# A change to a kernel

A Trainium2 kernel in raw Bass. Each change is traced through the code before it is run; then its result is given, and at the end why.

## The inputs

From the reference program:

~~~python
D_MODEL = 1024
BATCH = 1
SEQ = 1024
DEPTH = 1
N_MEM = 256
ATTN_HEADS = 8
ATTN_KV_HEADS = 2
ATTN_HEAD_DIM = 64
ATTN_WIDTH = ATTN_HEADS * ATTN_HEAD_DIM
ATTN_KV_WIDTH = ATTN_KV_HEADS * ATTN_HEAD_DIM
WINDOW = 128
BLOCK = 128
RET_HEADS = 4
RET_HEAD_DIM = 128
RET_WIDTH = RET_HEADS * RET_HEAD_DIM
RET_CHUNK = 128
MIX_WIDTH = ATTN_WIDTH + RET_WIDTH
IN_COLS = ATTN_WIDTH + 2 * ATTN_KV_WIDTH + 4 * RET_WIDTH
XA_HEADS = 4
XA_HEAD_DIM = D_MODEL // XA_HEADS
D_FF = -(-(8 * D_MODEL) // (3 * 256)) * 256
ROPE_THETA = 10000.0
EPS = 1e-6
kernel_name = "hybrid_swa_retention_memxattn_block"
_drawn_inputs = setup_inputs
def setup_inputs(seed: int = 0) -> dict:
    key = jax.random.key(seed)
    ks = jax.random.split(key, 24)
    f32 = jnp.float32
    def w(k, shape, fan_in):
        return jax.random.normal(k, shape, f32) * (fan_in ** -0.5)
    def gain(k, n):
        return 1.0 + 0.05 * jax.random.normal(k, (DEPTH, n), f32)
    base = 1.0 - jnp.exp2(-5.0 - jnp.arange(RET_HEADS, dtype=f32))
    base_logit = jnp.log(base / (1.0 - base))
    return {
        "x": jax.random.normal(ks[0], (BATCH, SEQ, D_MODEL), f32),
        "mem": jax.random.normal(ks[1], (BATCH, N_MEM, D_MODEL), f32),
        "norm_mix_pre": gain(ks[2], D_MODEL),
        "norm_mix_post": gain(ks[3], D_MODEL),
        "w_in": w(ks[4], (DEPTH, D_MODEL, IN_COLS), D_MODEL),
        "attn_sink": 0.5 * jax.random.normal(ks[5], (DEPTH, ATTN_HEADS), f32),
        "attn_out_norm": gain(ks[6], ATTN_WIDTH),
        "ret_decay_fwd": base_logit[None] + 0.1 * jax.random.normal(ks[7], (DEPTH, RET_HEADS), f32),
        "ret_decay_bwd": base_logit[None] + 0.1 * jax.random.normal(ks[8], (DEPTH, RET_HEADS), f32),
        "ret_gn": gain(ks[9], RET_WIDTH),
        "w_out": w(ks[10], (DEPTH, MIX_WIDTH, D_MODEL), MIX_WIDTH),
        "norm_xa_pre": gain(ks[11], D_MODEL),
        "norm_xa_post": gain(ks[12], D_MODEL),
        "norm_mem": gain(ks[13], D_MODEL),
        "xa_wq": w(ks[14], (DEPTH, D_MODEL, D_MODEL), D_MODEL),
        "xa_wkv": w(ks[15], (DEPTH, D_MODEL, 2 * D_MODEL), D_MODEL),
        "xa_wo": w(ks[16], (DEPTH, D_MODEL, D_MODEL), D_MODEL),
        "norm_ffn_pre": gain(ks[17], D_MODEL),
        "norm_ffn_post": gain(ks[18], D_MODEL),
        "ffn_w_gu": w(ks[19], (DEPTH, D_MODEL, 2 * D_FF), D_MODEL),
        "ffn_w_down": w(ks[20], (DEPTH, D_FF, D_MODEL), D_FF),
    }
def setup_inputs(seed=0):
    import zlib
    import numpy as np
    out = dict(_drawn_inputs(seed))
    spreads = {}
    factors = {'attn_sink': 8.0, 'ret_gn': 2.868}
    for name, (base, spread) in spreads.items():
        noise = np.random.default_rng([zlib.crc32(name.encode()), seed]).standard_normal(out[name].shape)
        drawn = base * np.exp(spread * noise) if base else spread * noise
        out[name] = __import__('jax').numpy.asarray(drawn.astype(out[name].dtype))
    for name, factor in factors.items():
        out[name] = (out[name] * factor).astype(out[name].dtype)
    return out
~~~

## The kernel

This version passes the check below. Parts that the changes do not touch are left out, as marked.

~~~python
from contextlib import ExitStack
import concourse.bass as bass
from concourse import mybir
import numpy as np
F32 = mybir.dt.float32
F32R = mybir.dt.float32r
ALU = mybir.AluOpType
ACT = mybir.ActivationFunctionType
AX = mybir.AxisListType
P = 128
D = 1024
S = 1024
NT = S // P
NK = D // P
# ... lines 15 to 25 left out
C_RK, C_RV, C_RG = C_RQ + RH * RD, C_RQ + 2 * RH * RD, C_RQ + 3 * RH * RD
IN_COLS = C_RG + RH * RD
ZW = 352
PLAIN = ((0, ZW), (ZW, C_RQ), (C_RQ, C_RK), (C_RK, C_RV))
NP = len(PLAIN)
A_SCALE = AD ** -0.5
R_SCALE = RD ** -0.5
X_SCALE = XD ** -0.5
RING = 4
NC = DFF // P
NG = NC // 2
U_Z = 0
U_ZS = U_Z + NP * NK
U_O = U_ZS + 7 * RING
U_KV = U_O + 2 * NK
U_Q = U_KV + 4 * NK
U_XO = U_Q + 7 * RING
U_F = U_XO + 4 * NK
TURNED = dict(x=0, qk=16, c=42, mem=58, h2=62, k=78, h3=82)
ACT_EV = dict(x=0, z=8, qk=40, c=53, o=69, h2=77, kv=93, k=101, q=105, xo=121)
DVE_EV = dict(x=0, qk=16, c=29, mem=45, h2=49, h3=65, end=81)
TILES = dict(z=0, oa=28, o=35, kv=49, q=53, xo=53)
TURNED_K = TURNED["h2"] + 8
ROPE_A = 9 * NT
ROPE_RQ = ROPE_A + 5 * NT
ROPE_R = ROPE_RQ + 5 * NT
PROD = 7
UNITS = PROD * NG
I_H2, I_H3, I_END = 18, 34, 50
SEQ_H3 = [(kind, 4 * half + t) for half in range(2) for kind, t in (
    ("post", 0), ("post", 1), ("pre", 0), ("post", 2), ("pre", 1), ("post", 3), ("pre", 2), ("pre", 3))]
SEQ_H2 = [("post", 0), ("post", 1), ("pre", 0), ("post", 2), ("pre", 1), ("post", 3), ("post", 4), ("pre", 2),
          ("post", 5), ("post", 6), ("pre", 3), ("post", 7), ("pre", 4), ("pre", 5), ("pre", 6), ("pre", 7)]
def c_prod(c, n=0):
    return 8 + PROD * (c - 1) + n if c else n
def c_weights(c, n=0):
    return 4 + PROD * (c - 1) + n if c else n
def c_sums(c, n=0):
    return 4 * (c - 1) + n
def c_copies(c, n=0):
    return 2 + 5 * (c - 1) + n if c else n
def c_joins(c, n=0):
    return 2 + 5 * (c - 1) + n if c else n
def turn_bank(n):
    if n < TURNED["qk"]:
        return 4 + n % 4
    if n < TURNED["mem"]:
        return (n - (TURNED["c"] if n >= TURNED["c"] else 0)) % 8
    if n < TURNED["h2"]:
        return n - TURNED["mem"]
    return 4 + (n - (TURNED["h3"] if n >= TURNED["h3"] else TURNED["h2"] if n >= TURNED["h2"] else TURNED["mem"])) % 4
def kv_seen(c, t):
    return ACT_EV["h2"] + 6 * c + t + 1 + (4 if c >= 2 else 0)
def h2_turned(t):
# ... lines 80 to 85 stand in the diff
def kv_lows(n):
    return n // RING - 3
def kv_beside(n):
    return NK + RING <= n < 2 * NK
def H2_HI(t):
    return ACT_EV["h2"] + 6 * (t // 2) + 2 + 2 * (t % 2) + (4 if t >= 4 else 0)
def width(n):
    return (min(n + 2, NT) - max(n - 1, 0)) * P
def host_constants():
    def rope(d):
        inv = np.float32(10000.0) ** (-np.arange(0, d, 2, dtype=np.float32) / np.float32(d))
        ang = np.arange(S, dtype=np.float32)[:, None] * inv.astype(np.float32)[None, :]
        t = np.stack([np.cos(ang.astype(np.float64)), np.sin(ang.astype(np.float64))]).astype(np.float32)
        return t.reshape(2, NT, P, d // 2).transpose(2, 0, 1, 3).reshape(P, -1)
    i = np.arange(P, dtype=np.float32)
    diff = i[None, :] - i[:, None]
    off = (np.arange(3 * P)[None, :] - P) - np.arange(P)[:, None]
    band = np.where(np.abs(off) <= P, 0.0, MASKED).astype(np.float32)
    decay = np.concatenate([np.maximum(diff, 0), np.maximum(-diff, 0),
                            np.broadcast_to(np.concatenate([i + 1, P - i]), (P, 2 * P))], 1).astype(np.float32)
    jv = np.repeat(np.stack([P - 1 - i, i], 1), RH, axis=1).astype(np.float32)
    return {
        "rope_tables": np.ascontiguousarray(np.concatenate([rope(AD), rope(RD)], 1)),
        "band": np.ascontiguousarray(band),
        "decay_powers": np.ascontiguousarray(decay),
        "value_powers": np.ascontiguousarray(jv),
        "identity": np.eye(P, dtype=np.float32),
    }
def build(nc, x, mem, norm_mix_pre, norm_mix_post, w_in, attn_sink, attn_out_norm, ret_decay_fwd,
          ret_decay_bwd, ret_gn, w_out, norm_xa_pre, norm_xa_post, norm_mem, xa_wq, xa_wkv, xa_wo,
          norm_ffn_pre, norm_ffn_post, ffn_w_gu, ffn_w_down, rope_tables, band_mask, decay_powers,
          value_powers, identity, out):
    with ExitStack() as ctx:
        def sb(name, shape, dt=F32):
            return ctx.enter_context(nc.sbuf_tensor(name, shape, dt))
        def sem(name):
            return ctx.enter_context(nc.semaphore(name))
        def overlay(*layouts):
            made = {}
            for n, layout in enumerate(layouts):
                with ExitStack() as inner:
                    use = ctx if n == len(layouts) - 1 else inner
                    for name, shape, dt in layout:
                        made[name] = use.enter_context(nc.sbuf_tensor(name, shape, dt))
            return made
        ident = sb("ident", [P, P])
        R = overlay(
            [("raw_a", [P, 4, 512], F32), ("wz", [P, 1, 2, 512], F32R), ("gate", [P, 2, 512], F32),
             ("t_sum", [P, 4, 512], F32)],
            [("right_a", [P, 2, 2, 512], F32R), ("scratch", [P, D], F32), ("free_3", [P, D], F32),
             ("left_a", [P, 2, 2, 512], F32R)],
            [("raw", [P, RING, 512], F32), ("w_hi", [P, RING, 512], F32R), ("w_lo", [P, RING, 512], F32R)],
        )
        raw, w_hi, w_lo, raw_a, wz, gate, t_sum, right_a, scratch, left_a = (
# ... lines 140 to 248 left out
        w_split = sem("w_split")
        kv_low = sem("kv_low")
        first_odd = sem("first_odd")
# ... lines 252 to 305 left out
        part_out = sem("part_out")
        part_in = sem("part_in")
        x_sc = sem("x_sc")
        x_mx = sem("x_mx")
        x_exp = sem("x_exp")
        x_nrm = sem("x_nrm")
        x_tr = sem("x_tr")
        x_pa = sem("x_pa")
        x_pd = sem("x_pd")
        x_pv = sem("x_pv")
        x_hi = sem("x_hi")
        x_lo = sem("x_lo")
        xo_rounded = sem("xo_rounded")
        xo_sq = sem("xo_sq")
        xo_ms = sem("xo_ms")
        xo_gain = sem("xo_gain")
        h_turned = sem("h_turned")
        h_act = sem("h_act")
        h_dve = sem("h_dve")
        t_rows = sem("t_rows")
        t_rows4 = sem("t_rows4")
        t_turned = sem("t_turned")
        t_high = sem("t_high")
        t_low = sem("t_low")
        x1_saved = [sem("x1_saved_0"), sem("x1_saved_1")]
        g_in = [[sem(f"g_in{i}{j}") for j in range(4)] for i in range(2)]
        g_hi = sem("g_hi")
        g_lo = sem("g_lo")
        g_sum = sem("g_sum")
        g_prod = sem("g_prod")
        c_act = sem("c_act")
        c_dve = sem("c_dve")
        f_sum = sem("f_sum")
        f_saved = [sem(f"f_saved{i}") for i in range(PROD)]
        f_in = [sem(f"f_in{i}") for i in range(4)]
        d_in = {n: sem(f"d_in_{n}") for n in ("11a", "11b", "11c", "11d", "12", "21a", "21b", "22")}
        left_hi = sem("left_hi")
        left_lo = sem("left_lo")
        right_hi = sem("right_hi")
        right_lo = sem("right_lo")
        d_sum = sem("d_sum")
        d_second = sem("d_second")
        d_t4 = sem("d_t4")
        d_prod = sem("d_prod")
        d_bank = sem("d_bank")
        e_act = sem("e_act")
        e_dve = sem("e_dve")
        half_sq = sem("half_sq")
        half_in = sem("half_in")
        x1_back = [sem(f"x1_back{i}") for i in range(3)]
        stored = sem("stored")
        first_sq = sem("first_sq")
        first_in = sem("first_in")
# ... lines 359 to 365 stand in the diff
        z_done, z_copied, z_joined, zt_summed, zt_high, zt_low = t_turned, t_high, left_hi, right_hi, xo_rounded, h_act
        T_TURNED, T_HIGH, LEFT_HI, RIGHT_HI, XO_ROUNDED, H_ACT = 21, 12, 20, 24, 8, 8
        vm_low, VM_LOW = part_in, NT
        win_v = w_in[0].rearrange("(k p) m -> k p m", p=P)
        wout_v = w_out[0].rearrange("(k p) m -> k p m", p=P)
        wkv_v = xa_wkv[0].rearrange("(k p) m -> k p m", p=P)
        wq_v = xa_wq[0].rearrange("(k p) m -> k p m", p=P)
        wo_v = xa_wo[0].rearrange("(k p) m -> k p m", p=P)
        wgu_v = ffn_w_gu[0].rearrange("(h k p) (two f) -> two h p k f", h=2, p=P, two=2)
        wd_v = ffn_w_down[0].rearrange("(g two p) m -> two p g m", two=2, p=P)
        f_rows = nc.dram_tensor("f_rows", [PROD, NG, P, 512], F32).ap()
        x1_rows = nc.dram_tensor("x1_rows", [NT, P, D], F32).ap()
        x1_mid = nc.dram_tensor("x1_mid", [NT, P, D], F32).ap()
        w_sums = nc.dram_tensor("w_sums", [len(WEIGHT_SUMS), RING, P, 512], F32).ap()
        z_sums = nc.dram_tensor("z_sums", [len(WEIGHT_SUMS), RING, P, 512], F32).ap()
        x_v = x[0].rearrange("(t p) d -> t p d", p=P)
        out_v = out[0].rearrange("(t p) d -> t p d", p=P)
        def rows(v, lo=0, hi=None):
            return v[0:1, :].partition_broadcast(P) if hi is None else v[0:1, lo:hi].partition_broadcast(P)
        def bank(b, n=512):
            return ps[:, b, 0:n]
        def first_raw(k):
            return raw[:, k, 0:ZW] if k < RING else z[:, k - RING, 2 * D:2 * D + ZW]
        def first_split(k):
            hi, lo = (w_hi3, w_lo3) if k < RING else (w_hi, w_lo)
            return hi[:, k % RING, 0:ZW], lo[:, k % RING, 0:ZW]
        def sum_stage(r, b):
            c = C_RK + 256 * (r % 2)
            return z[:, 2 * b:2 * b + 2, c:c + 256]
        LOWER_Z, UPPER_Z = slice(0, 512), slice(512, 1024)
        COLS_HI, COLS_LO = slice(C_RV, C_RG), slice(C_RG, IN_COLS)
        def z_weights(n):
            kind, k = PRODUCTS_Q[n // RING], n % RING
            if kind in WEIGHT_SUMS:
                return z_sums[WEIGHT_SUMS.index(kind), k]
            i, j = int(kind[0]) - 1, int(kind[1]) - 1
            return win_v[RING * j + k, :, C_RV + i * 512:C_RV + (i + 1) * 512]
        def z_tokens(kind, k):
            if kind in ("S1", "S2"):
                t = 4 + k if kind == "S1" else k
                return z_r[:, t, COLS_HI], z_r[:, t, COLS_LO]
            kk, c = {"11": (k, LOWER_Z), "12": (4 + k, LOWER_Z), "S4": (4 + k, UPPER_Z), "S3": (k, LOWER_Z),
                     "22": (4 + k, LOWER_Z)}[kind]
            return t_hi[:, kk, c], t_lo[:, kk, c]
        def z_tok_sum(i, h):
            k, kk = slice(2 * h, 2 * h + 2), slice(4 + 2 * h, 6 + 2 * h)
            b11, b12 = (t_hi[:, k, LOWER_Z], t_lo[:, k, LOWER_Z]), (t_hi[:, k, UPPER_Z], t_lo[:, k, UPPER_Z])
            b21, b22 = (t_hi[:, kk, LOWER_Z], t_lo[:, kk, LOWER_Z]), (t_hi[:, kk, UPPER_Z], t_lo[:, kk, UPPER_Z])
            t1, t2 = (z_r[:, kk, COLS_HI], z_r[:, kk, COLS_LO]), (z_r[:, k, COLS_HI], z_r[:, k, COLS_LO])
            dst, a, b = ((t1, b12, b11), (t2, b22, t1), (b11, t2, b11), (b21, b21, t2))[i]
            raw_hi, raw_lo = ((z[:, kk, COLS_HI], z[:, kk, COLS_LO]), (z[:, k, COLS_HI], z[:, k, COLS_LO]),
                              (t_hi_f[:, k, LOWER_Z], t_lo_f[:, k, LOWER_Z]),
                              (t_hi_f[:, kk, LOWER_Z], t_lo_f[:, kk, LOWER_Z]))[i]
# ... lines 419 to 464 left out
        def sum_home(n):
            kind, m = n // 4, n % 4
            high, low = tok_sums[(2, 1, 3, 4)[kind]]
            c = slice(m * P, (m + 1) * P)
            return high[:, :, c], low[:, :, c]
# ... lines 470 to 522 left out
        def _(sp):
            def load(u, k, dst, src):
                sp.wait_ge(w_split, u + (k - RING + 1))
# ... lines 526 to 531 left out
            for k in range(RING):
                sp.dma_start(first_raw(k), win_v[k, :, 0:ZW]).then_inc(w_loaded[k], 16)
            sp.dma_start(z[:, 1, 0:D], x_v[1]).then_inc(x_in[1], 16)
            for k in range(RING, NK):
                sp.dma_start(first_raw(k), win_v[k, :, 0:ZW]).then_inc(w_first[k % RING], 16)
            for t in range(2, NT):
                sp.dma_start(z[:, t, 0:D], x_v[t]).then_inc(x_in[t], 16)
            def sums_load(r):
                if r >= 2:
                    sp.wait_ge(sums_out[r % 2], SUMS_OUT + 64 * (r // 2))
# ... lines 542 to 545 left out
            def sums_store(r):
                sp.wait_ge(summed_w, SUMMED_W + 4 * (r + 1))
# ... lines 548 to 550 left out
            for u in range(NK, NP * NK):
# ... lines 552 to 554 left out
                if u % 2:
                    i = (u - NK) // 2
                    if i == 1:
                        sp.wait_ge(w_split, NK)
# ... lines 559 to 563 left out
            for i in range(2):
                sp.wait_ge(sums_out[i], SUMS_OUT + 64 * SUM_ROUNDS // 2)
# ... lines 566 to 594 left out
            def chunk_in(c):
                for b in (GATE_LO, GATE_HI, UP_LO, UP_HI) if c == 0 else (GATE_LO, UP_LO, GATE_HI, UP_HI):
                    if c == 0:
                        sp.wait_ge(w_split, U_F - RING + b + 1)
# ... lines 599 to 651 left out
            for u in range(4):
                left_in(u)
            sp.wait_ge(g_prod, c_prod(NC - 1, 3))
            down_in("11a", wd_11[:, 0:2, :], 0, 0, 2, 0)
            down_in("11b", wd_11[:, 2:4, :], 0, 2, 4, 0)
            down_in("11c", wd_11[:, 4:8, :], 0, 4, 8, 0)
            sp.wait_ge(g_prod, c_prod(NC - 1, 4))
            down_in("11d", wd_11[:, 8:NG, :], 0, 8, NG, 0)
            products_out(NC - 1)
            sp.wait_ge(g_prod, c_prod(NC))
            pieces = [("12", 0), ("12", 2), ("21", 0), ("12", 4), ("21", 2), ("12", 6), ("21", 4), ("12", 8), ("21", 6),
                      ("12", 10), ("21", 8), ("21", 10), ("22", 0), ("22", 2), ("22", 4), ("22", 6), ("22", 8), ("22", 10)]
            for n, (name, g) in enumerate(pieces):
                left_in(4 + n)
                g1 = min(g + 2, NG)
                if name == "12":
                    down_in("12", wd_rest[:, g:g1, :], 0, g, g1, 512)
                elif name == "21":
                    down_in("21a" if g < 6 else "21b", wd_rest[:, NG + g:NG + g1, :], 1, g, g1, 0)
                elif g < NG - 1:
                    down_in("22", wd_rest[:, 2 * NG + g:2 * NG + g1, :], 1, g, g1, 512)
                else:
                    down_in("22", wd_11[:, NG:NG + 1, :], 1, g, g1, 512)
            for u in range(2 * NG, UNITS):
                left_in(u)
                if u == 5 * NG + 3:
                    sp.wait_ge(d_t4, NG)
                    sp.wait_ge(x1_saved[0], 64)
                    sp.wait_ge(x1_saved[1], 64)
                    sp.dma_start(x1_8[:, :, :], x1_mid[0:4].rearrange("t p d -> p t d")).then_inc(x1_back[0], 16)
                    sp.dma_start(x1_7[:, :, :], x1_mid[4:6].rearrange("t p d -> p t d")).then_inc(x1_back[1], 16)
                    sp.dma_start(x1_6[:, :, :], x1_mid[6:8].rearrange("t p d -> p t d")).then_inc(x1_back[2], 16)
            for t in range(NT - 1):
                sp.wait_ge(out_ready, t + 1)
                sp.dma_start(out_v[tile_at(t)], x1_end(t)).then_inc(stored, 16)
            for half in range(2):
                c = slice(half * 512, (half + 1) * 512)
                sp.wait_ge(out_ready, NT + half)
                sp.dma_start(out_v[tile_at(NT - 1)][:, c], x1_end(NT - 1)[:, c]).then_inc(stored, 16)
            sp.wait_ge(stored, 16 * (NT + 1))
        @block.gpsimd
        def _(pool):
            def split(u, u0, k, width, loads=None, hi=w_hi, lo=w_lo, used=None):
                s = k % RING
                w_used_up = u + (k - RING + 1) if used is None else used
                n = 16 * ((u0 + k) // RING)
                pool.wait_ge(w_loaded[s], n if loads is None else loads * 16 + n)
                pool.wait_ge(w_used, w_used_up)
                nc.gpsimd.tensor_tensor(hi[:, s, 0:width], raw[:, s, 0:width],
                                        zero[:, 0:1].broadcast_to([P, width]), ALU.add).then_inc(w_rounded, 1)
                pool.wait_ge(w_rounded, u + (k + 1 - (4 * NK if u0 >= U_Q else 0) - (RING if u0 > U_O else 0)))
                nc.gpsimd.tensor_tensor(lo[:, s, 0:width], raw[:, s, 0:width], hi[:, s, 0:width].bitcast(F32),
                                        ALU.subtract).then_inc(w_split, 1)
            pool.wait_ge(set_up, 1)
# ... lines 706 to 714 stand in the diff
                if step == 0:
                    pool.wait_ge(sums_in[r % 2], SUMS_IN + 64 * (r // 2 + 1))
                    nc.gpsimd.tensor_tensor(a21, a21, a22, ALU.add).then_inc(summed_w, 1)
                elif step == 1:
                    pool.wait_ge(summed_w, done + 1)
                    nc.gpsimd.tensor_tensor(a11, a21, a11, ALU.subtract).then_inc(summed_w, 1)
                elif step == 2:
                    pool.wait_ge(summed_w, done + 2)
                    nc.gpsimd.tensor_tensor(a12, a12, a11, ALU.subtract).then_inc(summed_w, 1)
                else:
                    nc.gpsimd.tensor_tensor(a22, a22, a11, ALU.subtract).then_inc(summed_w, 1)
            def z_low(u, width):
                k = u % RING
                pool.wait_ge(w_rounded, u + 1)
                nc.gpsimd.tensor_tensor(w_lo[:, k, 0:width], raw[:, k, 0:width], w_hi[:, k, 0:width].bitcast(F32),
                                        ALU.subtract).then_inc(w_split, 1)
            for u in range(NK, NP * NK):
                c0, c1 = PLAIN[u // NK]
                z_low(U_Z + u, c1 - c0)
                r = (u - NK) // 2 - 1
                if 0 <= r < SUM_ROUNDS:
                    weight_sums(r, u % 2 * 2)
                    weight_sums(r, u % 2 * 2 + 1)
            for n in range(7 * RING):
                z_low(U_ZS + n, 512)
            pool.wait_ge(dk_v, 12)
            pool.wait_ge(sc_ready, NT * AH)
            for h in range(RH):
                pool.wait_ge(r_st, 2 * (h + 1))
                for f in range(2):
                    nc.gpsimd.tensor_tensor(qdec[f][:, h, :].rearrange("p (n i) -> p n i", n=NT),
                                            rqT[:, h, :].rearrange("p (n i) -> p n i", n=NT),
                                            qtab[:, h, f, :].unsqueeze(1).broadcast_to([P, NT, P]),
                                            ALU.mult).then_inc(r_qd, 1)
                if h == 1:
                    pool.wait_ge(gb_in, 32)
                    for t in range(NT):
                        pool.wait_ge(gate_on, t + 1)
                        g = z[:, t, C_RG:C_RG + RH * RD]
                        nc.gpsimd.tensor_tensor(g, g, gain_b[:, 512:1024], ALU.mult).then_inc(gated, 1)
            for k in range(RING):
                split(U_O, U_O, k, 512)
            def low_part(k):
                pool.wait_ge(o_rounded, k - RING + 1)
                nc.gpsimd.tensor_tensor(w_lo[:, k % RING, :], raw[:, k % RING, :], w_hi[:, k % RING, :].bitcast(F32),
                                        ALU.subtract).then_inc(w_split, 1)
            def mix(t):
                pool.wait_ge(r_n, 1 + RH * (t + 1))
                v = z[:, t, C_RQ:C_RQ + RH * RD]
                nc.gpsimd.tensor_tensor(v, v, z[:, t, C_RG:C_RG + RH * RD], ALU.mult).then_inc(mixed, 1)
            low_part(4)
            low_part(5)
            for t in range(5):
                mix(t)
# ... lines 769 to 772 left out
            def output_units(u0):
                pool.wait_ge(turned, TURNED["mem"])
                for k in range(RING):
                    split(u0 + NK, u0 + NK, k, 512, hi=w_hi2, lo=w_lo2, used=u0 + RING)
# ... lines 777 to 779 left out
            def mem_low(n):
# ... lines 781 to 784 left out
                hi, lo = memory_slots(n)
                nc.gpsimd.tensor_tensor(lo[:, k, :], raw[:, k, :], hi[:, k, :].bitcast(F32),
                                        ALU.subtract).then_inc(w_split, 2 if n and kv_on_dve(n - 1) else 1)
            for k in range(NK):
                pool.wait_ge(w_rounded, U_KV - RING + k + 1)
                nc.gpsimd.tensor_tensor(t_lo[:, k, 0:512], raw[:, k % RING, :], t_hi[:, k, 0:512].bitcast(F32),
                                        ALU.subtract).then_inc(w_split, 1)
# ... lines 792 to 794 left out
            for n in range(7 * RING):
                k = n % RING
                pool.wait_ge(q_rounded, Q_ROUNDED + n + 1)
                nc.gpsimd.tensor_tensor(w_lo[:, k, :], raw[:, k, :], w_hi[:, k, :].bitcast(F32),
                                        ALU.subtract).then_inc(w_split, 1)
            def xo_low(n):
                hi, lo = (w_hi2, w_lo2) if 3 * NK <= n < 3 * NK + RING else (w_hi, w_lo)
                pool.wait_ge(xo_rounded, XO_ROUNDED + n + 1)
                nc.gpsimd.tensor_tensor(lo[:, n % RING, :], raw[:, n % RING, :], hi[:, n % RING, :].bitcast(F32),
                                        ALU.subtract).then_inc(w_split, 1)
# ... lines 805 to 822 left out
            def weight_low(c, j):
                src = {0: raw_block(c, GATE_LO), 1: raw_block(c, GATE_HI), 2: weight_sum[2], 3: weight_sum[1],
                       4: weight_sum[3], 5: weight_sum[4], 6: raw_block(c, UP_HI)}[j]
                hi, lo = weight_slot(j)
                pool.wait_ge(g_hi, c_weights(c, j + 1))
                nc.gpsimd.tensor_tensor(lo, src, hi.bitcast(F32), ALU.subtract).then_inc(g_lo, 1)
            def first_low(m):
                high, low = first_weights(m)
                pool.wait_ge(g_hi, m + 1)
                nc.gpsimd.tensor_tensor(low, raw_a[:, m, :], high.bitcast(F32), ALU.subtract).then_inc(g_lo, 1)
# ... lines 833 to 859 left out
            def right_low(u):
                i, g = divmod(u, NG)
                hi, lo = right_slot(u)
                pool.wait_ge(right_hi, RIGHT_HI + u + 1)
                nc.gpsimd.tensor_tensor(lo, right_raw[i](g), hi.bitcast(F32), ALU.subtract).then_inc(right_lo, 1)
# ... lines 865 to 888 left out
        def _(pe):
            def transpose_to(b, col, src):
                return nc.tensor.transpose(ps[:, b, col:col + P], src, ident[:, :])
# ... lines 892 to 895 left out
            def product(u, nbanks, width, bank_free, operands, b0=0, nk=NK, done=tile_done, ready=None, between=lambda: None):
                for k in range(nk):
                    if k == RING:
                        between()
                    if ready is None:
                        pe.wait_ge(w_split, u + (k + 1))
                    else:
                        ready(k)
                    for t in range(nbanks):
                        if k == 0:
                            bank_free(t)
                        last = three(ps[:, b0 + t, 0:width], *operands(k, t), k == 0, k == nk - 1)
                        if t == nbanks - 1:
                            last.then_inc(w_used, 1)
                        elif k == nk - 1:
                            last.then_inc(done, 1)
            def rows_by_weights(hi, lo, width):
                def operands(k, t):
                    s = k % RING
                    return (hi[:, k, t * P:(t + 1) * P], lo[:, k, t * P:(t + 1) * P],
                            w_hi[:, s, 0:width], w_lo[:, s, 0:width])
                return operands
            def last_piece(u, bank_free, hi2, lo2, tiles=range(NT), last_order=range(NK), behind=lambda t: None):
                for t in tiles:
                    bank_free(t)
                    for n, k in enumerate(last_order if t == tiles[-1] else range(NK)):
                        if t == tiles[0]:
                            pe.wait_ge(w_split, u + k + 1)
                        hi, lo = (hi2, lo2) if k < RING else (w_hi, w_lo)
                        last = three(ps[:, t, :], t_hi[:, k, t * P:(t + 1) * P], t_lo[:, k, t * P:(t + 1) * P],
                                     hi[:, k % RING, :], lo[:, k % RING, :], n == 0, n == NK - 1)
                        if t == tiles[-1]:
                            last.then_inc(w_used, 1)
                        elif n == NK - 1:
                            last.then_inc(tile_done, 1)
                    behind(t)
            def turn_rows(t, srcs, b, ready, free):
                ready()
                for half in range(2):
                    free(half)
                    for j in range(4):
                        last = transpose_to(b + half, j * P, srcs(4 * half + j))
                    last.then_inc(turned, 1)
            pe.wait_ge(ident_in, 16)
            def turn_x(t):
                turn_rows(t, lambda j: z[:, t, j * P:(j + 1) * P], 4 + 2 * (t % 2),
                          lambda: pe.wait_ge(scaled, t + 1),
                          lambda half: pe.wait_ge(dve_ev, 2 * (t - 2) + half + 1) if t >= 2 else None)
            def first_piece(t):
                pe.wait_ge(dve_ev, 2 * t + (2 if t else 1))
                if t >= 4:
                    pe.wait_ge(z0_out, t - 3)
                order = range(NK) if t < NT - 1 else [*range(RING, NK), *range(RING)]
                for n, k in enumerate(order):
# ... lines 950 to 959 stand in the diff
                    if t == NT - 1:
# ... lines 961 to 966 stand in the diff
            for t in range(1, NT):
                if t + 1 < NT:
                    turn_x(t + 1)
                first_piece(t)
            for c in range(1, NP):
                c0, c1 = PLAIN[c]
                product(c * NK + U_Z, NT, c1 - c0,
                        (lambda t: pe.wait_ge(z0_out, t + 5) if t < 4 else None) if c == 1 else
                        (lambda t: pe.wait_ge(act_ev, c * NT + (ACT_EV["z"] - NT + t + 1))),
                        rows_by_weights(t_hi, t_lo, c1 - c0))
            def z_product(j):
                kind = PRODUCTS_Q[j]
                first, b0 = kind in ("11", "S1", "S2"), 4 if kind in ("S1", "S4") else 0
                for k in range(RING):
                    pe.wait_ge(w_split, U_ZS + RING * j + k + 1)
                    if kind in ("S1", "S2", "S3", "22") and k % 2 == 0:
                        pe.wait_ge(zt_low, 2 * ("S1", "S2", "S3", "22").index(kind) + k // 2 + 1)
                    for m in range(4):
                        if k == 0:
                            if kind == "11":
                                pe.wait_ge(act_ev, ACT_EV["z"] + NT * (NP - 1) + m + 1)
                            elif kind == "12":
                                pe.wait_ge(z_copied, m + 1)
                            elif kind == "S1":
                                pe.wait_ge(act_ev, ACT_EV["z"] + NT * (NP - 1) + 4 + m + 1)
                            elif kind == "S4":
                                pe.wait_ge(z_joined, m + 1)
                            elif kind == "S2":
                                pe.wait_ge(z_copied, 4 + m + 1)
                            elif kind == "S3":
                                pe.wait_ge(z_joined, 8 + m + 1)
                            elif kind == "22":
                                pe.wait_ge(z_joined, 12 + m + 1)
                        c = slice(m * P, (m + 1) * P)
                        high, low = z_tokens(kind, k)
                        last = three(ps[:, b0 + m, :], high[:, c], low[:, c], w_hi[:, k, :], w_lo[:, k, :],
                                     first and k == 0, k == RING - 1, not first)
                        if m == 3:
                            last.then_inc(w_used, 1)
                        elif k == RING - 1:
                            last.then_inc(z_done, 1)
            for j in range(7):
                z_product(j)
            pe.wait_ge(z_copied, 12)
            groups = [(lambda t, j=j: z[:, t, C_Q + j * P:C_Q + (j + 1) * P], ROPE_A)
                      for j in range(G)]
            groups += [(lambda t: z[:, t, C_K:C_V], ROPE_A)]
            groups += [(lambda t, o=C_RQ + h * RD: z[:, t, o:o + RD], ROPE_RQ if h < RH else ROPE_R) for h in range(2 * RH)]
            pe.wait_ge(act_ev, ACT_EV["qk"])
            for i in range(2 * len(groups)):
                src, steps = groups[i // 2]
                pe.wait_ge(roped, steps)
                if i < 4:
                    pe.wait_ge(z_joined, 16 + i + 1)
# ... lines 1021 to 1131 left out
            def half_product(k0, done0):
                for k in range(k0, k0 + 4):
                    pe.wait_ge(w_split, U_O + k + 1)
# ... lines 1135 to 1185 left out
            def kv_ready(n):
                if kv_on_dve(n):
                    pe.wait_ge(kv_low, kv_lows(n))
                else:
                    pe.wait_ge(w_split, U_KV + n + 1)
            def memory_rows(c):
                def operands(k, t):
                    hi, lo = memory_slots(c * NK + k)
                    weights = (hi[:, k % RING, :], lo[:, k % RING, :]) if c else (t_hi[:, k, 0:512], t_lo[:, k, 0:512])
# ... lines 1195 to 1204 left out
            def query_product(j):
                kind = PRODUCTS_Q[j]
                half, kk = {"11": (0, 0), "12": (0, 4), "S1": (512, 0), "S4": (512, 4), "S3": (0, 0), "22": (0, 4)}.get(kind, (0, 0))
                high, low = (tq_hi, tq_lo) if kind == "S2" else (t_hi[:, kk:kk + 4, half:half + 512],
                                                                 t_lo[:, kk:kk + 4, half:half + 512])
                first, b0 = kind in ("11", "S1", "S2"), 4 if kind in ("S1", "S4") else 0
                for k in range(RING):
                    pe.wait_ge(w_split, U_Q + RING * j + k + 1)
                    if kind in ("S2", "S3", "22") and k % 2 == 0:
                        pe.wait_ge(tok_low, TOK_LOW + 2 * ("S2", "S3", "22").index(kind) + k // 2 + 1)
                    for m in range(4):
# ... lines 1216 to 1231 left out
                        last = three(ps[:, b0 + m, :], w_hi[:, k, w], w_lo[:, k, w], high[:, k, :], low[:, k, :],
# ... lines 1233 to 1298 left out
            def quarter(q):
                u = U_XO + q * NK
                for k in range(NK):
# ... lines 1302 to 1305 left out
                    pe.wait_ge(w_split, u + k + 1)
# ... lines 1307 to 1325 left out
            def first_chunk(n):
                m, bank_no, first, high, low, c = (
# ... lines 1328 to 1342 left out
                for k in range(4):
                    w = slice(k * P, (k + 1) * P)
                    kk = 4 * (m % 2) + k
                    last = three(ps[:, bank_no, :], w_high[:, w], w_low[:, w], high[:, kk, c:c + 512], low[:, kk, c:c + 512],
# ... lines 1347 to 1454 left out
        def _(act):
# ... lines 1456 to 1472 left out
            act.dma_start(ident[:, :], identity).then_inc(ident_in, 16)
# ... lines 1474 to 1477 left out
            def first_round(k):
                act.wait_ge((w_loaded if k < RING else w_first)[k % RING], 16)
                nc.scalar.activation(first_split(k)[0], first_raw(k), ACT.Copy).then_inc(w_rounded, 1)
# ... lines 1481 to 1554 left out
            for i in range(2):
                act.wait_ge(sums_out[i], SUMS_OUT + 64 * SUM_ROUNDS // 2)
# ... lines 1557 to 1818 left out
            def xo_round(n):
                act.wait_ge(w_loaded[n % RING], 16 * ((U_XO + n) // RING))
                if 3 * NK <= n < 3 * NK + RING:
                    hi, used = w_hi2, U_XO + NK + 1
                else:
                    hi, used = w_hi, U_XO + n + 1 - (RING if n < 3 * NK else 2 * RING)
                act.wait_ge(w_used, used)
                nc.scalar.activation(hi[:, n % RING, :], raw[:, n % RING, :], ACT.Copy).then_inc(xo_rounded, 1)
# ... lines 1827 to 2072 left out
                nc.scalar.activation(rms[:, i:i + 1], ss[:, i:i + 1], ACT.Sqrt, bias=first_ms(t), scale=1.0 / D).then_inc(rooted, 1)
            for u in range(4, UNITS):
                i, g = divmod(u, NG)
                left_high(u)
                right_high(u)
                if g == 3 and i in (1, 3, 4):
                    down_copy(i - 1)
                if i == 5 and 7 <= g < NG:
                    t = g - 7
                    act.wait_ge(half_sq, 4)
                    act.wait_ge(e_dve, t + 1)
                    if t:
                        act.wait_ge(first_sq, t)
                    nc.scalar.activation(scratch[:, 0:512], yf[:, t, 0:512], ACT.Square,
                                         accum_out=first_ss(t)).then_inc(first_sq, 1)
                if i == 5 and 3 <= g < 7:
                    t = g - 3
                    act.wait_ge(e_dve, 4 + t + 1)
                    if t:
                        act.wait_ge(half_sq, t)
                    nc.scalar.activation(scratch[:, 0:512], yf[:, 4 + t, 512:1024], ACT.Square,
                                         accum_out=first_ss(4 + t)).then_inc(half_sq, 1)
                if i == 6 and 3 <= g < 7:
                    t = g - 3
                    act.wait_ge(first_sq, 4)
                    act.wait_ge(e_dve, 8 + t + 1)
                    nc.scalar.activation(scratch[:, 0:512], yf[:, t, 512:1024], ACT.Square,
                                         accum_out=ss[:, I_END + t:I_END + t + 1]).then_inc(summed, 1)
                    root_of(t)
            for t in range(4, NT):
                act.wait_ge(d_bank, 18 + t - 3)
                nc.scalar.activation(scratch[:, 0:512], bank(down_bank_no(6, t - 4)), ACT.Square,
                                     accum_out=ss[:, I_END + t:I_END + t + 1]).then_inc(summed, 1)
                root_of(t)
        @block.vector
        def _(dve):
            inversions = 0
            def invert(i):
                nonlocal inversions
                inversions += 1
                dve.wait_ge(rooted, i + 1)
                nc.vector.reciprocal(rstd[:, i:i + 1], rms[:, i:i + 1]).then_inc(inverted, 1)
                dve.wait_ge(inverted, inversions)
            def lo_parts(hi_count, n, hi, lo, col):
                for half in range(2):
                    dve.wait_ge(act_ev, hi_count + half + 1)
                    b = turn_bank(n + half)
                    nc.vector.tensor_tensor(lo[:, 4 * half:4 * half + 4, col:col + P],
                                            bank(b).rearrange("p (k i) -> p k i", k=4),
                                            hi[:, 4 * half:4 * half + 4, col:col + P].bitcast(F32),
                                            ALU.subtract).then_inc(dve_ev, 1)
            nc.vector.memset(zero[:, :], 0.0).then_inc(set_up, 1)
            nc.vector.memset(eps[:, :], EPS).then_inc(set_up, 1)
            nc.vector.memset(one[:, :], 1.0).then_inc(set_up, 1)
# ... lines 2127 to 2136 stand in the diff
                nc.vector.scalar_tensor_tensor(out=z[:, t, 0:D], in0=z[:, t, 0:D], scalar=rstd[:, t:t + 1],
                                               in1=gain_a[:, :], op0=ALU.mult, op1=ALU.mult).then_inc(scaled, 1)
                if t == 0:
                    first_low(1)
                    lo_parts(ACT_EV["x"], TURNED["x"], t_hi, t_lo, 0)
                    for k in (3, 5, 7):
                        first_low(k)
                elif t >= 2:
                    lo_parts(ACT_EV["x"] + 2 * (t - 1), TURNED["x"] + 2 * (t - 1), t_hi, t_lo, (t - 1) * P)
            lo_parts(ACT_EV["x"] + 2 * (NT - 1), TURNED["x"] + 2 * (NT - 1), t_hi, t_lo, (NT - 1) * P)
            def z_tok_raw(i, h):
                n = 2 * i + h
                _, a, b, raw_hi, raw_lo = z_tok_sum(i, h)
                if i == 0:
                    dve.wait_ge(dve_ev, 2 * NT)
                    dve.wait_ge(rooted, NT)
                    dve.wait_ge(w_split, NK)
                elif i == 1:
                    dve.wait_ge(zt_low, h + 1)
                else:
                    dve.wait_ge(w_used, U_ZS + RING * (i - 1))
                    dve.wait_ge(zt_low, 2 + h + 1)
                nc.vector.tensor_tensor(raw_lo, a[1].bitcast(F32), b[1].bitcast(F32), ALU.subtract).then_inc(zt_summed, 1)
                nc.vector.tensor_tensor(raw_hi, a[0].bitcast(F32), b[0].bitcast(F32), ALU.subtract).then_inc(zt_summed, 1)
                dve.wait_ge(zt_summed, 3 * n + 2)
                nc.vector.tensor_tensor(raw_lo, raw_hi, raw_lo, ALU.add).then_inc(zt_summed, 1)
            def z_tok_low(i, h):
                dst, _, _, _, raw_lo = z_tok_sum(i, h)
                dve.wait_ge(zt_high, 2 * i + h + 1)
                nc.vector.tensor_tensor(dst[1], raw_lo, dst[0].bitcast(F32), ALU.subtract).then_inc(zt_low, 1)
            def z_chunk(j, m):
                if m < 3:
                    dve.wait_ge(z_done, 3 * j + m + 1)
                else:
                    dve.wait_ge(w_used, U_ZS + RING * (j + 1))
            def z_join(n, j, b0, dst, other):
                for m in range(4):
                    z_chunk(j, m)
                    if n < 2:
                        dve.wait_ge(z_copied, m + 1)
                    else:
                        dve.wait_ge(z_joined, 4 * n)
                    nc.vector.tensor_tensor(dst(m), bank(b0 + m), other(m), ALU.add).then_inc(z_joined, 1)
            def z12(m):
                return z[:, 4 + m, COLS_HI]
            def z21(m):
                return z[:, m, COLS_LO]
            def z22(m):
                return z[:, 4 + m, COLS_LO]
            rope_steps = 0
            def rope(t, c0, c1, d, cos, sin, pieces):
                nonlocal rope_steps
                n = rope_steps
# ... lines 2190 to 2492 left out
            def tok_low_part(i, h):
                high, low = tok_sum_of(i, h)[0]
                dve.wait_ge(tok_high, TOK_HIGH + 2 * i + h + 1)
                nc.vector.tensor_tensor(low, tq_sum[:, 2 * h:2 * h + 2, :], high.bitcast(F32), ALU.subtract).then_inc(tok_low, 1)
# ... lines 2497 to 2614 left out
            def sum_low(n):
                high, low = sum_home(n)
                dve.wait_ge(t_high, T_HIGH + n + 1)
                nc.vector.tensor_tensor(low, four(bank(6 + n % 2)), high.bitcast(F32), ALU.subtract).then_inc(t_low, 1)
# ... lines 2619 to 2684 left out
            def left_low(u):
                hi, lo = left_slot(u)
                dve.wait_ge(left_hi, LEFT_HI + u + 1)
                nc.vector.tensor_tensor(lo, left_raw(u), hi.bitcast(F32), ALU.subtract).then_inc(left_lo, 1)
# ... lines 2689 to 2822 left out
~~~

## The check

Each version is built for the chip and then run in the instruction-level simulator with its race detector on. The run must end, and the outputs must be finite and agree with the reference within bounds. A version can fail by a data race, a semaphore race, a deadlock, NaN or inf, wrong values, a read of memory that it has not written, or a refusal by the build. The simulator fills memory that was never written with NaN and refuses most reads of bytes that still belong to an earlier tile.

## Change 1, to the kernel above

~~~diff
--- before.py
+++ after.py
@@ -80,6 +80,7 @@
     return TURNED["h2"] + 2 * t + (4 if t >= 4 else 0)
 PRODUCTS_Q = ("11", "12", "S1", "S4", "S2", "S3", "22")
 WEIGHT_SUMS = ("S1", "S2", "S3", "S4")
+WARM_UP = 12
 SUM_ROUNDS = 2 * RING
 def kv_on_dve(n):
     return n >= 2 * NK and n % RING == 2
@@ -359,7 +360,7 @@
         y_gain = sem("y_gain")
         out_ready = sem("out_ready")
         sums_in, sums_out, summed_w = [w_first[0], w_first[2]], [w_first[1], w_first[3]], first_odd
-        SUMS_IN, SUMS_OUT, SUMMED_W = 16, 16, 3
+        SUMS_IN, SUMS_OUT, SUMMED_W = 16, 16, NK // 2
         q_rounded, q_done, q_copied, q_joined, Q_ROUNDED, Q_DONE, Q_COPIED, Q_JOINED = dk_a, r_st, r_yc, r_vd, 14, 8, 8, 8
         tok_summed, tok_high, tok_low, TOK_SUMMED, TOK_HIGH, TOK_LOW = r_scan, r_sm, r_qd, 60, 8, 8
         x1_out, X1_OUT = pow_in, 32
@@ -706,9 +707,10 @@
             for k in range(0, NK, 2):
                 hi, lo = first_split(k)
                 pool.wait_ge(w_rounded, k + 1)
-                if k:
-                    pool.wait_ge(first_odd, k // 2)
-                nc.gpsimd.tensor_tensor(lo, first_raw(k), hi.bitcast(F32), ALU.subtract).then_inc(w_split, 2 if k else 1)
+                if k == NK - 2:
+                    pool.wait_ge(first_odd, 2)
+                nc.gpsimd.tensor_tensor(lo, first_raw(k), hi.bitcast(F32), ALU.subtract).then_inc(
+                    w_split, NK - 3 if k == NK - 2 else 1)
             def weight_sums(r, step):
                 a11, a12, a21, a22 = (sum_stage(r, b) for b in range(4))
                 done = SUMMED_W + 4 * r
@@ -950,10 +952,10 @@
                     if t == 0:
                         if k == RING:
                             pe.wait_ge(dve_ev, 2)
-                        if k % 2 and k < NK - 1:
+                        if k % 2:
                             pe.wait_ge(first_odd, (k + 1) // 2)
                         else:
-                            pe.wait_ge(w_split, k + 1)
+                            pe.wait_ge(w_split, NK if k == NK - 2 else k // 2 + 1)
                     hi, lo = first_split(k)
                     last = three(ps[:, t % 4, 0:ZW], t_hi[:, k, t * P:(t + 1) * P], t_lo[:, k, t * P:(t + 1) * P],
                                  hi, lo, n == 0, n == NK - 1)
@@ -961,6 +963,8 @@
                         last.then_inc(w_used, 1)
                     elif n == NK - 1:
                         last.then_inc(tile_done, 1)
+            for i in range(WARM_UP):
+                transpose_to(3, i % 4 * P, ident[:, :])
             turn_x(0)
             first_piece(0)
             turn_x(1)
@@ -2127,10 +2131,7 @@
             def first_low(k):
                 hi, lo = first_split(k)
                 dve.wait_ge(w_rounded, k + 1)
-                if k == NK - 1:
-                    dve.wait_ge(w_split, NK - 1)
-                low = nc.vector.tensor_tensor(lo, first_raw(k), hi.bitcast(F32), ALU.subtract)
-                low.then_inc(w_split, 1) if k == NK - 1 else low.then_inc(first_odd, 1)
+                nc.vector.tensor_tensor(lo, first_raw(k), hi.bitcast(F32), ALU.subtract).then_inc(first_odd, 1)
             dve.wait_ge(ga_in, 16)
             for t in range(NT):
                 invert(t)
~~~

### Trace

1. The hunks in order.
 - `WARM_UP = 12`, a new constant.
 - `SUMMED_W` goes from 3 to `NK // 2` = 4, the base of the counts on `summed_w`, which is `first_odd`.
 - Pool, even first-piece units 0, 2, 4, 6: the waits on `first_odd` at k = 2 and 4 go, and the one at k = 6 falls from 3 to 2. The increments of `w_split` become 1, 1, 1, 5.
 - PE, `first_piece(0)`: odd k always waits on `first_odd`; even k waits on new `w_split` values.
 - PE: twelve transposes of `ident` into PSUM bank 3 before `turn_x(0)`.
 - DVE, `first_low`: the wait of k = 7 on `w_split` goes, and its increment moves from `w_split` to `first_odd`.

2. Counts. Old `w_split`: 1, 3, 5, 7 from Pool, then 8 from DVE at k = 7; `first_odd` ended at 3. New: Pool takes `w_split` to 1, 2, 3, then by `NK - 3` = 5 to 8. DVE takes `first_odd` to 1, 2, 3, 4 for k = 1, 3, 5, 7. The total of `w_split` is still 8, so `z_low(8)` still makes 9 and `product` for c = 1, k = 0 still waits for 8 + 0 + 1 = 9. `first_odd` ends at 4, which is the new `SUMMED_W`.

3. PE waits at t = 0. k = 0: `w_split` 1; k = 1: `first_odd` 1; k = 2: `w_split` 2; k = 3: `first_odd` 2; k = 4: `w_split` 3; k = 5: `first_odd` 3; k = 6: `w_split` 8; k = 7: `first_odd` 4. Each value is reached only once the low part of that unit is written, since on `w_split` only Pool counts here and on `first_odd` only DVE. Later t have no such wait, and PE has passed all eight by then.

4. Is there a cycle? DVE does `first_low(1)`, then `lo_parts` for tile 0, then `first_low` 3, 5, 7. `lo_parts` needs `turn_x(0)`, which PE issues before `first_piece(0)`. Pool's k = 6 needs `first_odd` 2, which is `first_low(3)`, and that, behind `lo_parts`, needs only `w_rounded` 4. DVE no longer waits for Pool here. PE's k = 4 waits for `dve_ev` 2 from that same `lo_parts`. No engine waits on a later instruction of its own chain.

5. `w_split` at 8 no longer means that unit 7, or unit 5, is split. Who relies on it? First the SP loads: `sp.wait_ge(w_split, u + (k - RING + 1))`. Units 8 to 11 go to `raw[0..3]` and wait for 5, 6, 7, 8. Under the new counts each of these needs Pool's k = 6 increment. That instruction comes after Pool's lows of k = 0 and 2, whose own increments are in the sum, and after `first_odd` 2, which is DVE's reads of `raw[1]` and `raw[3]`. ACT's rounding of units 0 to 6 is covered by `w_rounded` 7. Units 5 and 7 live in `z`, not in `raw`, so the loads do not need them. This closes on `pool.wait_ge(first_odd, 2)`.

6. Next, `dve.wait_ge(w_split, NK)` in `z_tok_raw`. The columns are C_RV = 1792, C_RG = 2304, IN_COLS = 2816, while `first_raw(4..7)` sits in `z[:, 0..3, 2048:2400]`. For i = 0 the raw sums go to rows 4 to 7; for i = 1 they go to rows 0 to 3 and do overlap. Pool's reads of rows 0 and 2 are done at `w_split` 8. Rows 1 and 3 are read by DVE itself in `first_low(5)` and `first_low(7)`. Is DVE's later write ordered after its own reads? PE waits for `first_odd` 4 inside `first_piece(0)`, before `turn_x(1)` and the later turns. Those feed the ACT evacuations counted in `act_ev`, which DVE's `lo_parts` for later tiles waits on. So DVE has waited, through PE and ACT, on its own four increments before `z_tok_raw`. Closed.

7. Third, `sp.wait_ge(w_split, NK)` at i == 1. The lines after it are left out. The semaphores reused there are `sums_in` = `w_first[0]`, `w_first[2]` and `sums_out` = `w_first[1]`, `w_first[3]`. ACT's `first_round(7)` waits for `w_first[3]` to reach 16, and `w_split` 8 now proves only `w_rounded` 7. Can a second increment of `w_first[3]` pass that wait? The loads count on indices 0 and 2, units 4 and 6, both rounded at `w_rounded` 7. The stores count on 1 and 3, but each waits for `summed_w` of `SUMMED_W + 4 * (r + 1)`, at least 8, which Pool produces only after `z_low(8)` to `z_low(10)` have seen `w_rounded` 9 to 11. That is beyond unit 7. Closed.

8. The shared semaphore `first_odd`: Pool used to wait for all of DVE's increments before adding its own as `summed_w`; now it waits for two of four. Can Pool's first sum be counted before DVE's third or fourth? `weight_sums(0, ...)` runs at u = 10, since (10 - 8) // 2 - 1 = 0, after `z_low(8)`. That writes `w_lo[:, 0]`, which held unit 4's low part until PE's t = 7 pass, and its only wait is `w_rounded` 9. ACT's rounding of unit 8 writes `w_hi[:, 0]`, likewise held until then; its own wait is in left-out lines, but `w_used`, incremented at t = `NT - 1`, is the count for that slot. PE reaches t = 7 only past `first_odd` 4 at t = 0. So the order runs DVE, PE, ACT, Pool, as far as the unchanged unit-8 rounding waits for its slot.

9. Sums with the new base. r = 0: `done` = 4; step 0 makes 5, step 1 waits for 5 and makes 6, step 2 waits for 6 and makes 7, step 3 makes 8. The store of r = 0 waits for 4 + 4 = 8. r = 3: `done` = 16, store at 20. r = 7: 32, store at 36. All agree; a literal 3 elsewhere is not printed.

10. Unit 7's own operands. `first_low(7)` writes `w_lo[:, 3]` after `w_rounded` 8, and PE reads it after `first_odd` 4. Unit 11, the next user of the slot, needs PE's last pass over it. The dropped wait on `w_split` 7 only ordered the increments on the shared count, and DVE no longer increments it here.

11. The warm-up. `pe.wait_ge(ident_in, 16)` stands before it, so `ident` is written. Output columns are `i % 4 * P` with width 128: 0 to 511, inside bank 3's 512 fp32. Data and identity are 128 by 128 F32, the form `transpose_to` already uses. Columns are rewritten three times by PE alone; the Trainium skill's PSUM page says matmuls start and complete in program order and PSUM writes land in issue order.

12. Does bank 3 hold anything else then? `turn_x` uses banks 4 to 7. The first use of bank 3 is `first_piece(3)`, `t % 4` = 3, whose first matmul has `n == 0` as start. The PSUM page says `first_mm` clears the written bits and overwrites, so the identity values do not add into the z tile. An fp32 transpose's set bits are cleared the same way. Nothing printed reads the bank before that product's completion. No warm-up carries an increment, so `turned` and `tile_done` keep their counts.

13. No fault is found. The riskiest point is the early 8 on `w_split` with units 5 and 7 still open; `pe.wait_ge(first_odd, (k + 1) // 2)`, now covering k = 7, carries their ordering onward, and `pool.wait_ge(first_odd, 2)` covers the raw slots. What remains uncertain is a left-out user of `w_split` 8 or of `first_odd`. The forecast is that the version passes.

Verdict before the run: it passes the check (chance of passing: 87 in 100).

### Result

The version passed the check. It also gave the right result on a Trainium2 chip.

## Why change 1 passed

A near version failed with a semaphore race:

~~~text
SemaphoreRace: DVE (I-12986) increments semaphore 111:w_split from 4 to 8 and is not ordered after PE (I-2508)'s wait for it >= 1, which can be met by Pool (I-1175) (incremented it to 1) and also by this update: on hardware the wait may pass after either.
~~~

From that version to this one:

~~~diff
--- before.py
+++ after.py
@@ -361,5 +361,5 @@
         out_ready = sem("out_ready")
         sums_in, sums_out, summed_w = [w_first[0], w_first[2]], [w_first[1], w_first[3]], first_odd
-        SUMS_IN, SUMS_OUT, SUMMED_W = 16, 16, 3
+        SUMS_IN, SUMS_OUT, SUMMED_W = 16, 16, NK // 2
         q_rounded, q_done, q_copied, q_joined, Q_ROUNDED, Q_DONE, Q_COPIED, Q_JOINED = dk_a, r_st, r_yc, r_vd, 14, 8, 8, 8
         tok_summed, tok_high, tok_low, TOK_SUMMED, TOK_HIGH, TOK_LOW = r_scan, r_sm, r_qd, 60, 8, 8
@@ -708,5 +708,8 @@
                 hi, lo = first_split(k)
                 pool.wait_ge(w_rounded, k + 1)
-                nc.gpsimd.tensor_tensor(lo, first_raw(k), hi.bitcast(F32), ALU.subtract).then_inc(w_split, 1)
+                if k == NK - 2:
+                    pool.wait_ge(first_odd, 2)
+                nc.gpsimd.tensor_tensor(lo, first_raw(k), hi.bitcast(F32), ALU.subtract).then_inc(
+                    w_split, NK - 3 if k == NK - 2 else 1)
             def weight_sums(r, step):
                 a11, a12, a21, a22 = (sum_stage(r, b) for b in range(4))
@@ -950,8 +953,8 @@
                         if k == RING:
                             pe.wait_ge(dve_ev, 2)
-                        if k % 2 and k < NK - 1:
+                        if k % 2:
                             pe.wait_ge(first_odd, (k + 1) // 2)
                         else:
-                            pe.wait_ge(w_split, NK if k >= NK - 2 else k // 2 + 1)
+                            pe.wait_ge(w_split, NK if k == NK - 2 else k // 2 + 1)
                     hi, lo = first_split(k)
                     last = three(ps[:, t % 4, 0:ZW], t_hi[:, k, t * P:(t + 1) * P], t_lo[:, k, t * P:(t + 1) * P],
@@ -2129,6 +2132,5 @@
                 hi, lo = first_split(k)
                 dve.wait_ge(w_rounded, k + 1)
-                low = nc.vector.tensor_tensor(lo, first_raw(k), hi.bitcast(F32), ALU.subtract)
-                low.then_inc(w_split, NK // 2) if k == NK - 1 else low.then_inc(first_odd, 1)
+                nc.vector.tensor_tensor(lo, first_raw(k), hi.bitcast(F32), ALU.subtract).then_inc(first_odd, 1)
             dve.wait_ge(ga_in, 16)
             for t in range(NT):
~~~

The place most easily broken is the set of increments on `w_split` during the first piece. PE's k = 0 wait is for 1, and Pool should be the only engine able to meet it. In the near version DVE's `first_low(7)` also incremented that semaphore, by `NK // 2` = 4, with nothing ordering it after Pool's increments or after PE's wait for 1; its waits reach only ACT's rounding and the tile 0 turns, which PE issues before that wait. The message names exactly that: DVE raises `w_split` from 4 to 8, unordered after PE's wait for `>= 1`, which Pool or this update could meet. On a chip PE could then read a low part of unit 0 that Pool had not written.

The passing version moves DVE's increment to `first_odd`, so `w_split` is raised only by Pool here: 1, 2, 3, 8. PE's k = 7 accordingly waits for `first_odd` 4, and `SUMMED_W` becomes 4 because Pool reuses that semaphore as `summed_w`. Pool's `then_inc(w_split, NK - 3 if k == NK - 2 else 1)` keeps the total at 8. `pool.wait_ge(first_odd, 2)` before it keeps 8 meaning that units 1 and 3 have left `raw`. The kernel before the change also let DVE increment `w_split`, but `dve.wait_ge(w_split, NK - 1)` stood before it, after all of Pool's increments.

The rule comes from the message: an increment by a second engine that can meet a wait which another engine's increments can also meet without it must be ordered after that wait or, as in the kernel before the change, after the increments that already meet it.

The trace in hindsight. The forecast was right. Steps 2 and 3 decided it: DVE leaves `w_split`, and each wait of tile 0 then has one engine able to meet it; the near version's race is what that separation prevents. Recounted: 1 + 1 + 1 + 5 = 8, four increments on `first_odd`, store counts 8, 20 and 36 for r = 0, 3 and 7. Step 11 has a slip, since twelve transposes over four column groups write each column three times and so rewrite it twice. Steps 6, 7 and 8 rested in part on left-out lines: ACT's evacuations, the lines after `sp.wait_ge(w_split, NK)`, and the rounding of unit 8. The pass settles those doubts for the checker, and the separate chip run gave the right result.

To carry over. When one engine stops waiting for another before incrementing a semaphore both raise, check every earlier wait that its increment could meet; moving it to a semaphore of its own also means recounting later users, here `SUMMED_W`, and the total that others await.
